# Transformer block: attention, convolution and squared-ReLU feed-forward with seven-product matrix multiplication

A Trainium2 kernel in Tile, and a series of changes to it. Each change is traced through the code, then its result is given.

The kernel normalises 1056 token columns, runs attention and convolution branches, projects the joined result through `w_out`, and keeps the residual rows in `x2`. The up projection then walks sixteen 256-column passes `p`, and the down projection walks chunks of four passes; both replace a 2 × 2 block product by seven products, with operands split into a high and a low part. TensorE accumulates in `psF` tiles, ScalarE writes the high parts, VectorE writes the low parts and the block sums, and DMA moves weights and stores intermediate results in `ud`. Buffers are slots of tagged pools such as `act[0]`, `act[1]`, `q2`, `wq` and `bigp`: a tile takes a slot at its first write and returns it after its last access, tiles of one tag are first written in code order, and data dependencies order everything else.

## The inputs

The reference program's inputs, by name, type and shape:

~~~text
x_prompt: float32 [1, 1024, 1024]
x_sample: float32 [1, 32, 1024]
cache_k: float32 [1, 1, 1024, 4, 128]
cache_v: float32 [1, 1, 1024, 4, 128]
state_conv: float32 [1, 1, 30, 512]
rel_bias: float32 [32, 4]
ln1_g: float32 [1, 1024]
w_in: float32 [1, 1024, 2560]
lambda_q1: float32 [1, 64]
lambda_k1: float32 [1, 64]
lambda_q2: float32 [1, 64]
lambda_k2: float32 [1, 64]
subln_g: float32 [1, 128]
w_dw: float32 [1, 31, 512]
b_dw: float32 [1, 512]
conv_ln_g: float32 [1, 512]
conv_ln_b: float32 [1, 512]
w_out: float32 [1, 1024, 1024]
ln2_g: float32 [1, 1024]
w_up: float32 [1, 1024, 4096]
w_down: float32 [1, 4096, 1024]
ln_f_g: float32 [1024]
~~~

## The kernel

This version passes the check below. Parts that the changes do not touch are left out, as marked.

~~~python
from collections import deque
from contextlib import ExitStack
import concourse.bass as bass
import concourse.tile as tile
from concourse import mybir
from concourse._compat import with_exitstack
F32 = mybir.dt.float32
F32R = mybir.dt.float32r
AF = mybir.ActivationFunctionType
ALU = mybir.AluOpType
AX = mybir.AxisListType
P = 128
D = 1024
KC = D // P
NT = 1024
NS = 32
TOK = NT + NS
H = 4
HD = 64
VD = 128
WB = 512
DFF = 4096
CW = 31
PAD = CW - 1
EPS = 1e-6
BIG = 1e30
LAM_INIT = 0.2
HT, GW = TOK // 2, TOK // 4
GRP = ((0, 256), (256, 272), (528, 272), (800, 256))
TT = [(P * j, P) for j in range(8)] + [(NT, NS)]
XSET = ((0, 1), (2, 3, 4), (5, 6), (7, 8))
AGRP = ((0, 384), (384, 384), (768, 288))
ORDER, ATT_RATE = "a0b1cd23", 3
LN_RATE, LN_AT, TAIL_RATE = 2, 69, 1
C_ID, C_SC, C_M, C_CUT, C_J, C_OH, C_SS, C_END = 0, 128, 192, 194, 0, 128, 512, 640
@with_exitstack
def hybrid_step(ctx: ExitStack, tc: tile.TileContext, t):
    nc = tc.nc
    PS = bass.MemoryType.PSUM
    cp = ctx.enter_context(tc.tile_pool(name="cp", bufs=1))
    bigp = ctx.enter_context(tc.tile_pool(name="bigp", bufs=8))
    tTp = ctx.enter_context(tc.tile_pool(name="tTp", bufs=2))
    act = [ctx.enter_context(tc.tile_pool(name=f"act{i}", bufs=4)) for i in range(2)]
    pps = ExitStack()
    psS = pps.enter_context(tc.tile_pool(name="psS", bufs=2, space=PS))
    psM = pps.enter_context(tc.tile_pool(name="psM", bufs=2, space=PS))
    psT = pps.enter_context(tc.tile_pool(name="psT", bufs=2, space=PS))
    dram = ctx.enter_context(tc.tile_pool(name="dram", bufs=1, space=bass.MemoryType.DRAM))
# ... lines 49 to 52 left out
    def split(pool, raw, kc, n, eng=None):
        hi = pool.tile([P, kc, n], F32R, tag="whi", name="whi")
        nc.scalar.activation(hi[:], raw, AF.Copy)
        lo = pool.tile([P, kc, n], F32R, tag="wlo", name="wlo")
        (eng or nc.vector).tensor_tensor(lo[:], raw, hi[:].bitcast(F32), ALU.subtract)
        return hi, lo
    def load_block(w, c0, ks=range(KC), eng=None, early=False):
        r = {}
        rp, rt = (tTp, "tT") if early else (rawp, "raw")
        for q in range(0, len(ks), 4):
            kk = ks[q : q + 4]
            n = len(kk)
            raw = rp.tile([P, 4, P], F32, tag=rt, name="raw")
            dma(raw[:, :n], w[P * kk[0] : P * kk[0] + P * n, c0 : c0 + P].rearrange("(c p) n -> p c n", p=P))
            hi, lo = split(wp, raw[:, :n], n, P, eng)
            for c, k in enumerate(kk):
                r[k] = (hi[:, c, :], lo[:, c, :])
        return r
    def products(out, w, ks, cols, xh, xl, k_outer=False):
        seq = [(a, b, k) for a, b in ((0, xh), (0, xl), (1, xh)) for k in ks]
        if k_outer:
            seq.sort(key=lambda e: ks.index(e[2]))
        for i, (a, b, k) in enumerate(seq):
            nc.tensor.matmul(out, w[k][a][:, cols], b[k], start=i == 0, stop=i == len(seq) - 1)
    bg = deque()
    def tick(n):
        for _ in range(n):
            if bg:
                bg.popleft()()
    cst = cp.tile([P, C_CUT], F32, tag="cst", name="cst")
    mhalf = cp.tile([P, 4], F32, tag="mhalf", name="mhalf")
    ones = cp.tile([P, 1], F32, tag="ones", name="ones")
# ... lines 85 to 87 left out
    def act_tiles(nm):
        return [
            [[act[th].tile([P, 4, HT], F32R, tag="q", name=f"{nm}{p}{kh}{th}") for th in range(2)] for kh in range(2)]
            for p in "hl"
        ]
    def act_groups(hi, lo):
        return [
            [[a[k // 4][c0 // HT][:, k % 4, c0 % HT : c0 % HT + n] for k in range(KC)] for a in (hi, lo)]
            for c0, n in GRP
        ]
    def act_cols(a, k, c0, n):
        r = []
        for th in range(2):
            b0, b1 = max(c0, HT * th), min(c0 + n, HT * th + HT)
            if b0 < b1:
                r.append((a[k // 4][th][:, k % 4, b0 - HT * th : b1 - HT * th], b0 - c0, b1 - b0))
        return r
    x2 = [None] * KC
    ph1 = ExitStack()
    accp = ph1.enter_context(tc.tile_pool(name="accp", bufs=1))
    up_ = ph1.enter_context(tc.tile_pool(name="up", bufs=2))
    w4 = ph1.enter_context(tc.tile_pool(name="w4", bufs=5))
    w2 = ph1.enter_context(tc.tile_pool(name="w2", bufs=4))
    vp = ph1.enter_context(tc.tile_pool(name="vp", bufs=2))
    ldp = ph1.enter_context(tc.tile_pool(name="ldp", bufs=2))
    stp = ph1.enter_context(tc.tile_pool(name="stp", bufs=2))
    d0p = ph1.enter_context(tc.tile_pool(name="d0p", bufs=1))
    rawp = ph1.enter_context(tc.tile_pool(name="rawp", bufs=2))
    wp = ph1.enter_context(tc.tile_pool(name="wp", bufs=4))
    sm = ph1.enter_context(tc.tile_pool(name="sm", bufs=4))
    def small_params():
        cs2 = tTp.tile([P, C_END], F32, tag="tT", name="cs2")
        dma(cs2[:], t["cst2"])
        rows = tTp.tile([P, 640], F32, tag="tT", name="rows")
# ... lines 122 to 127 left out
        st = ldp.tile([P, WB], F32, tag="ld", name="st")
        dma(st[0:PAD, :], t["state_conv"][0, 0])
        ps = psT.tile([P, 512], F32, tag="tp", name="pprm")
# ... lines 131 to 134 left out
        pcol = cp.tile([P, 21], F32, tag="pcol", name="pcol")
# ... lines 136 to 138 left out
        wdw = cp.tile([P, 4, 48], F32, tag="wdw", name="wdw")
# ... lines 140 to 144 left out
        st2 = cp.tile([P, 4, 32], F32, tag="st2", name="st2")
# ... lines 146 to 148 left out
        lq = w2.tile([P, 4, HD], F32, tag="w2", name="lq")
        for i, nm in enumerate(("lambda_q1", "lambda_k1", "lambda_q2", "lambda_k2")):
            dma(lq[:, i, :], t[nm].broadcast_to([P, HD]))
        ld = sm.tile([P, 4], F32, tag="ld", name="ld", bufs=1)
# ... lines 153 to 157 left out
        neglam = cp.tile([P, 2], F32, tag="neglam", name="neglam")
# ... lines 159 to 163 left out
        rb = sm.tile([32, H], F32, tag="rb", name="rb", bufs=1)
        dma(rb[:], t["rel_bias"])
        pb = psT.tile([P, 512], F32, tag="tp", name="pbv")
        nc.tensor.matmul(pb[0:H, 0:384], rb[:], cs2[0:32, C_OH : C_OH + 384], start=True, stop=True)
        bv = w2.tile([H, 384], F32, tag="w2", name="bv")
        nc.vector.tensor_copy(bv[:], pb[0:H, 0:384])
        bvd = dram.tile([H, 384], F32, tag="bvd", name="bvd")
        dma(bvd[:], bv[:])
        hk = w4.tile([P, H, 256], F32, tag="w4", name="hk")
        hs = w2.tile([64, 2, 160], F32, tag="w2", name="hs")
# ... lines 174 to 179 left out
        nbd = dram.tile([H, P, 256], F32, tag="nbd", name="nbd")
        for h2 in range(2):
            pn = psT.tile([P, 512], F32, tag="tp", name="pn")
# ... lines 183 to 186 left out
            nb = w2.tile([P, 2, 256], F32, tag="w2", name="nb")
# ... lines 188 to 190 left out
        pn = psT.tile([P, 512], F32, tag="tp", name="pn2")
# ... lines 192 to 194 left out
        sb = w2.tile([P, 2, 160], F32, tag="w2", name="sb")
        nc.vector.tensor_copy(sb[:].rearrange("p h k -> p (h k)"), pn[:, 0:320])
        sbd = dram.tile([P, 2, 160], F32, tag="sbd", name="sbd")
# ... lines 198 to 202 left out
    def x_load(j):
        c0, n = TT[j]
        xts[j] = w4.tile([P, D], F32, tag="w4", name="xt")
        dma(xts[j][:n], x_p[c0 : c0 + n] if n == P else x_s)
    XT = []
    xTd = dram.tile([P, KC, TOK], F32, tag="xTd", name="xTd")
    rss = {}
    def x_stat(j):
        c0, n = TT[j]
        ss = sm.tile([P, 1], F32, tag="ss", name="ss")
        if j < 2:
            nc.vector.tensor_tensor_reduce(
                ac[:n, j % 4, 0:D], xts[j][:n], xts[j][:n], 1.0, 0.0, ALU.mult, ALU.add, ss[:n]
            )
        else:
            nc.scalar.activation(ac[:n, j % 4, 0:D], xts[j][:n], AF.Square, accum_out=ss[:n])
        rss[j] = sm.tile([P, 1], F32, tag="rs", name="rs")
        nc.vector.tensor_scalar(rss[j][:n], ss[:n], 1.0 / D, EPS, ALU.mult, ALU.add)
        nc.gpsimd.tensor_tensor(rss[j][:n], rss[j][:n], mhalf[:n, 0:1], ALU.pow)
    def x_group(g):
# ... lines 223 to 225 left out
        for k in range(0, KC, 2):
            ps = psS.tile([P, 2, 512], F32, tag="S", name="pst")
# ... lines 228 to 233 left out
            for kk in range(2):
                if g == 0:
                    XT.append(bigp.tile([P, TOK], F32, tag="big", name="xT"))
                nc.scalar.activation(XT[k + kk][:, c0 : c0 + w], ps[:, kk, 0:w], AF.Copy)
        pr = psT.tile([P, 512], F32, tag="tp", name="prx")
# ... lines 239 to 243 left out
        for k in range(KC):
            hf = w2.tile([P, 512], F32, tag="w2", name="hfx")[:, 0:w]
# ... lines 246 to 259 left out
    def dense(w, kind, ix, g, k_outer=False):
        c0, n = GRP[g]
        pt = psM.tile([P, 512], F32, tag="mm", name="pm")
        ps = pt[:, 0:n]
        products(ps, w, range(KC), slice(0, P), *hx[g], k_outer=k_outer)
        if kind == "b":
            if g == 0:
                u2s[ix] = up_.tile([P, 1116], F32, tag="u2", name="u2")
# ... lines 268 to 280 left out
        elif kind == "q":
            if g == 0:
                kq["q", ix] = kq_tiles()
                qbs[ix] = vp.tile([P, 2, NS], F32, tag="qb", name="qb", bufs=3)
# ... lines 285 to 295 left out
        else:
            if g == 0:
                tT[kind, ix] = tTp.tile([P, TOK], F32, tag="tT", name="tT")
            nc.scalar.activation(tT[kind, ix][:, c0 : c0 + n], ps, AF.Copy)
    def natural(src, ps, half):
        for s in range(4):
            c0 = 512 * half + P * s
            nc.tensor.transpose(ps[:, P * s : P * s + P], src[:, c0 : c0 + P], ident)
    def kq_tiles():
        return [bigp.tile([P, TOK], F32R, tag="big", name=nm) for nm in ("kqh", "kql")]
    def kq_split(src):
        hi, lo = kq_tiles()
        nc.scalar.activation(hi[:, 0:NT], src[:, 0:NT], AF.Copy)
        nc.vector.tensor_tensor(lo[:, 0:NT], src[:, 0:NT], hi[:, 0:NT].bitcast(F32), ALU.subtract)
        return hi, lo
    late = deque()
    def k_out(ix, kT, half):
        ps = psM.tile([P, 512], F32, tag="mm", name="pk")
        st = stp.tile([P, 4, P], F32, tag="st", name="stk")
        if half < 2:
            natural(kT, ps, half)
            nc.scalar.activation(st[:].rearrange("p j d -> p (j d)"), ps[:], AF.Copy)
            dma(t["o_k_prompt"][0, 0, 512 * half : 512 * half + 512, ix, :].rearrange("(j p) d -> p j d", p=P), st[:])
        else:
            nc.tensor.transpose(ps[0:NS, 0:P], kT[:, NT:TOK], ident)
            nc.scalar.activation(st[0:NS, 0, :], ps[0:NS, 0:P], AF.Copy)
            dma(t["o_k_sample"][0, 0, :, ix, :], st[0:NS, 0, :])
    def dense_end(kind, ix):
        if kind == "a":
# ... lines 325 to 327 left out
            ps = psM.tile([P, 512], F32, tag="mm", name="pco")
            nc.tensor.transpose(ps[0:PAD, 0:P], u2[:, 1024:1054], ident)
            nc.tensor.transpose(ps[0:PAD, P : 2 * P], u2[:, 1086:1116], ident)
            co = stp.tile([32, 256], F32, tag="st", name="co")
# ... lines 332 to 343 left out
        elif kind == "k":
            kT = tT.pop(("k", ix))
            kq["k", ix] = kq_split(kT)
            kns[ix] = vp.tile([P, NS], F32, tag="kns", name="kns", bufs=3)
            nc.vector.tensor_copy(kns[ix][:], kT[:, NT:TOK])
            late.extend([lambda half=half: k_out(ix, kT, half) for half in range(3)])
        elif kind == "v":
            vT = tT.pop(("v", ix))
            nbs[ix] = vp.tile([P, 256], F32, tag="nb", name="nb")
            dma(nbs[ix][:], nbd[ix])
            Vh[ix] = vp.tile([P, 8, P], F32, tag="V", name="V")
            for half in range(2):
                ps = psM.tile([P, 512], F32, tag="mm", name="pv")
                natural(vT, ps, half)
                nc.scalar.activation(Vh[ix][:, 4 * half : 4 * half + 4, :], ps[:].rearrange("p (j d) -> p j d", j=4), AF.Copy)
            ps = psM.tile([P, 512], F32, tag="mm", name="pv2")
            nc.tensor.transpose(ps[0:NS, 0:P], vT[:, NT:TOK], ident)
            vn[ix] = vp.tile([NS, P], F32, tag="vn", name="vn")
# ... lines 362 to 364 left out
    NY, NE = 543, 558
    d0s = {}
    def conv_step(cb, j):
# ... lines 368 to 374 left out
        elif j == 16:
            d0s[cb] = d0p.tile([P, NE], F32, tag="d0", name="d0")
# ... lines 377 to 390 left out
    def ln_tile(j):
        c0, n = TT[j]
        a0 = c0 if n == P else 1054
        ps = psM.tile([P, 4, P], F32, tag="mm", name="pln")
        for cb in (3, 2, 1, 0):
            nc.tensor.transpose(ps[:n, cb, :], acc[cb][:, a0 : a0 + n], ident)
        yn[j] = ac[:, :, c0 : c0 + P] if n == P else up_.tile([P, 4, P], F32, tag="u2", name="yn")
        y = yn[j]
        nc.scalar.activation(y[:n], ps[:n], AF.Copy)
        st = sm.tile([P, 6], F32, tag="st6", name="st6")
        nc.vector.bn_stats(st[:n], y[:n])
        mv = sm.tile([P, 2], F32, tag="mv", name="mv")
        nc.vector.bn_aggr(mv[:n], st[:n])
        rs = sm.tile([P, 2], F32, tag="rsl", name="rsl")
# ... lines 405 to 408 left out
    def ln_back(g, cb):
        c0, w = AGRP[g]
        ps = psM.tile([P, 512], F32, tag="mm", name="plb")
        for j in range(3 * g, 3 * g + 3):
            t0, n = TT[j]
            nc.tensor.transpose(ps[:, t0 - c0 : t0 - c0 + n], yn[j][:n, cb, :], ident[:n, :n])
        th = stp.tile([P, 384], F32, tag="st", name="thc")
        gs, bs = pcol[:, 4 + cb : 5 + cb], pcol[:, 8 + cb : 9 + cb]
        nc.scalar.activation(th[:, :w], ps[:, :w], AF.Tanh, scale=gs, bias=bs)
        z2 = acc[cb][:, c0 : c0 + w]
        nc.scalar.activation(z2, ps[:, :w], AF.Identity, scale=gs, bias=bs)
        nc.vector.scalar_tensor_tensor(z2, th[:, :w], 1.0, z2, ALU.add, ALU.mult)
    def to_cat(kc, c0, n, src):
        for (hi, o, m), (lo, _, _) in zip(act_cols(cath, kc, c0, n), act_cols(catl, kc, c0, n)):
            nc.scalar.activation(hi, src[:, o : o + m], AF.Copy)
            nc.vector.tensor_tensor(lo, src[:, o : o + m], hi.bitcast(F32), ALU.subtract)
    spilled = {}
    pend = []
    ascr = dram.tile([P, 2, H, TOK], F32, tag="ascr", name="ascr")
    def att_scores(h, i, s0):
# ... lines 429 to 432 left out
        mn = sm.tile([P, 4], F32, tag="mn", name="mn")
        s1 = sm.tile([P, 2], F32, tag="s1", name="s1")
        if i < 4:
            st = psS.tile([P, 2, 512], F32, tag="S", name="ps")
            sc = [st[:, m, 0:nk] for m in range(2)]
        else:
            sc = [psS.tile([P, 1024], F32, tag="S", name="ps")[:, 0:nk] for m in range(2)]
# ... lines 440 to 451 left out
        for m in range(2):
# ... lines 453 to 458 left out
            if i >= 4 or m == 0:
                pt = w4.tile([P, 1024], F32, tag="w4", name="p")
# ... lines 461 to 470 left out
    def att_values(h, i, a, o, ss):
        nb_ = i + 1
        aT = w4.tile([P, 1024], F32, tag="w4", name="aT") if i >= 4 else w2.tile([P, 512], F32, tag="w2", name="aT")
        for j0 in range(0, nb_, 4):
            j1 = min(nb_, j0 + 4)
            ps = psT.tile([P, 512], F32, tag="tp", name="pat")
# ... lines 477 to 479 left out
        po = psT.tile([P, P], F32, tag="tp", name="po")
# ... lines 481 to 484 left out
    def sub_norm(h, g, o, ss, n, nb_, s0, gc):
        rs = sm.tile([P, 3], F32, tag="rsq" if s0 is not None else "rss", name="rsq", bufs=2)
        if s0 is None:
            nc.vector.tensor_scalar(rs[:n, :nb_], ss[:n, :nb_], 1.0 / VD, EPS, ALU.mult, ALU.add)
        else:
            nc.vector.scalar_tensor_tensor(rs[:, :nb_], s0[:, :nb_], EPS, s0[:, :nb_], ALU.mult, ALU.mult)
            nc.vector.scalar_tensor_tensor(rs[:, :nb_], ss[:, :nb_], 1.0 / VD, rs[:, :nb_], ALU.mult, ALU.add)
        nc.gpsimd.tensor_tensor(rs[:n, :nb_], rs[:n, :nb_], mhalf[:n, :nb_], ALU.pow)
        nc.vector.tensor_tensor(
            o[:n, :nb_, :], o[:n, :nb_, :], rs[:n, :nb_].unsqueeze(2).to_broadcast([n, nb_, P]), ALU.mult
        )
        return lambda: sub_norm_out(h, g, o, n, nb_, s0, gc)
    def sub_norm_out(h, g, o, n, nb_, s0, gc):
        ps = psT.tile([P, 512], F32, tag="tp", name="pot")
# ... lines 499 to 504 left out
        for hc, sl, c, m in parts:
            c0, src = AGRP[g][0] + c, ps[:, sl]
            if cath is None:
                his = [(w2.tile([P, 384], F32R, tag="w2", name="ahi")[:, 0:m], 0, m)]
                los = [(w2.tile([P, 384], F32R, tag="w2", name="alo")[:, 0:m], 0, m)]
# ... lines 510 to 543 left out
    def sample_scores(pr, half, hh):
        ck = t["cache_k"][0, 0]
        if half == 0 and hh == 0:
            ssc[pr] = w4.tile([P, TOK], F32, tag="w4", name="psm")
        h = 2 * pr + hh
        kn = ldp.tile([P, 4, P], F32, tag="ld", name="kn")
        dma(kn[:], ck[512 * half : 512 * half + 512, h, :].rearrange("(j p) d -> p j d", p=P))
        pk = psT.tile([P, 512], F32, tag="tp", name="pkc")
        for s in range(4):
            nc.tensor.transpose(pk[:, P * s : P * s + P], kn[:, s, :], ident)
        kc = w2.tile([P, 512], F32, tag="w2", name="kc")
        nc.scalar.activation(kc[:], pk[:], AF.Copy)
        r = slice(64 * hh, 64 * hh + 64)
        ps = psT.tile([P, 512], F32, tag="tp", name="pss")
# ... lines 558 to 560 left out
    def sample_softmax(pr):
        p = ssc.pop(pr)
        pn = psT.tile([P, 512], F32, tag="tp", name="psn")
# ... lines 564 to 567 left out
        sb = ldp.tile([P, 160], F32, tag="ld", name="sb")
        dma(sb[:], sbd[:, pr, :])
        mn = sm.tile([P, 1], F32, tag="mns", name="mns", bufs=1)
# ... lines 571 to 573 left out
        s = sm.tile([P, 4], F32, tag="ssm", name="ssm", bufs=1)
        nc.scalar.activation(p[:], p[:], AF.Exp, bias=mn[:, 0:1], scale=-1.0, accum_out=s[:, 0:1])
        nc.vector.reciprocal(s[:, 3:4], s[:, 0:1])
        misc = w2.tile([P, 384], F32, tag="w2", name="misc")
# ... lines 578 to 580 left out
    def sample_combine(pr):
        p, misc, cf = sat[pr]
        pt = psT.tile([P, 512], F32, tag="tp", name="pst2")
        for j in range(8):
            nc.tensor.matmul(pt[:, 64 * j : 64 * j + 64], p[:, P * j : P * j + P], cf, start=True, stop=True)
        aT = w2.tile([P, 512], F32, tag="w2", name="aTs")
        nc.scalar.activation(aT[:], pt[:], AF.Copy)
        sat[pr] = aT, misc
        pt2 = psT.tile([P, 512], F32, tag="tp", name="pst3")
        nc.tensor.matmul(pt2[0:NS, 0:64], p[:, 1024:TOK], cf, start=True, stop=True)
        nc.scalar.activation(misc[0:NS, 64:128], pt2[0:NS, 0:64], AF.Copy)
    sss = {}
    def sample_values(pr, hh):
# ... lines 594 to 597 left out
        if hh == 0:
            sss[pr] = sm.tile([P, 3], F32, tag="sss", name="sss", bufs=1)
        ss = sss[pr]
        h = 2 * pr + hh
        po = psT.tile([P, P], F32, tag="tp", name="pso")
        for half in range(2):
            vc = ldp.tile([P, 4, P], F32, tag="ld", name="vc")
# ... lines 605 to 618 left out
    def resid(ob):
        if ob in (4, 5):
            x2[ob] = tTp.tile([P, TOK], F32, tag="tT", name="x2")
        else:
            x2[ob] = bigp.tile([P, TOK], F32, tag="big", name="x2")
        dma(x2[ob][:], xTd[:, ob, :])
# ... lines 625 to 627 left out
    def scores(h, i):
        g = i // 3
        if i % 3 == 0:
            s0s[h, g] = sm.tile([P, 3], F32, tag="s0", name="s0")
        cur[h, i] = att_scores(h, i, s0s[h, g][:, i % 3 : i % 3 + 1])
    def unit(h, i):
# ... lines 634 to 638 left out
        if i % 3 == 0:
            os_[h, g] = (
                w2.tile([P, 3, P], F32, tag="w2", name="o"), sm.tile([P, 3], F32, tag="ssq", name="ssq")
# ... lines 642 to 647 left out
    def flush():
        while pend:
            pend.pop(0)()
    def att_tick(n):
        for _ in range(n):
            if att:
                att.popleft()()
            if smp:
                smp.popleft()()
# ... lines 657 to 663 left out
    ac = accp.tile([P, 4, 1088], F32, tag="acc", name="ac")
# ... lines 665 to 667 left out
    g1r = stp.tile([KC, P], F32, tag="st", name="g1r")
# ... lines 669 to 671 left out
    pg = psT.tile([P, 512], F32, tag="tp", name="pg")
    nc.tensor.transpose(pg[:, 0:KC], g1r[:], ident[0:KC, 0:KC])
    g1c = cp.tile([P, KC], F32, tag="g1c", name="g1c")
# ... lines 675 to 693 left out
    for n in range(2, len(blocks)):
# ... lines 695 to 716 left out
        if kind == "q" and ix % 2:
            for half in range(2):
                for hh in range(2):
                    smp.append(lambda pr=ix // 2, half=half, hh=hh: sample_scores(pr, half, hh))
    cath, catl = act_tiles("cat")
    cx = act_groups(cath, catl)
    for th in range(2):
        for cb in range(4):
            bg.append(lambda cb=cb, th=th: to_cat(4 + cb, HT * th, HT, acc[cb][:, HT * th : HT * th + HT]))
    def out_part(ob, w, ks, gs=range(4), k_outer=True):
        for g in gs:
            c0, n = GRP[g]
            pt = psM.tile([P, 512], F32, tag="mm", name="pm")
            products(pt[:, 0:n], w, ks, slice(0, P), *cx[g], k_outer=k_outer)
            xs = x2[ob][:, c0 : c0 + n]
            nc.vector.tensor_tensor(xs, pt[:, 0:n], xs, ALU.add)
    while len(att) > 7:
        att_tick(1)
        tick(TAIL_RATE)
    flush()
    from_scratch()
    PARTS = [0, 1], [4, 5, 6, 7], [2, 3]
    def part(i, ob):
        out_part(ob, load_block(w_out, P * ob, PARTS[i], eng=nc.gpsimd), PARTS[i])
    for o2 in range(0, 6, 2):
        w = {}
        for ob in (o2, o2 + 1):
            resid(ob)
            w[ob] = load_block(w_out, P * ob, PARTS[0], eng=nc.gpsimd)
        for gs in ((0, 1), (2, 3)):
            for ob in (o2, o2 + 1):
                out_part(ob, w[ob], PARTS[0], gs)
    tick(len(bg))
    while att or smp:
        att_tick(1)
    flush()
# ... lines 753 to 759 left out
    sm2 = ctx.enter_context(tc.tile_pool(name="sm2", bufs=2, side="right"))
    ph2 = ExitStack()
    wq = ctx.enter_context(tc.tile_pool(name="wq", bufs=14, reuse_waits="tile"))
    q2 = ctx.enter_context(tc.tile_pool(name="q2", bufs=8, reuse_waits="tile"))
    def quad(pool, nm, dt=F32):
        return pool.tile([P, 4, HT], dt, tag="q", name=nm)
    def split_to(raw, hi, lo):
        nc.scalar.activation(hi, raw, AF.Copy)
        nc.vector.tensor_tensor(lo, raw, hi.bitcast(F32), ALU.subtract)
        return hi, lo
    def w_tile(nm, dt=F32R):
        return wq.tile([P, 4, P], dt, tag="w", name=nm)
    def w_raw(w, r0, c0, n=4):
        raw = w_tile("wraw", F32)[:, 0:n, :]
        dma(raw, w[r0 : r0 + P * n, c0 : c0 + P].rearrange("(c p) n -> p c n", p=P))
        return raw
    def w_split(raw):
        if raw.shape[1] == 2:
            both = w_tile("wboth")
            return split_to(raw, both[:, 0:2, :], both[:, 2:4, :])
        return split_to(raw, w_tile("whi")[:], w_tile("wlo")[:])
    B = [[quad(q2, f"B{kh}{th}") for th in range(2)] for kh in range(2)]
    Bs = [[quad(q2, f"B{kh}0{p}", F32R) for p in "hl"] for kh in range(2)]
    def rows_in(ob, c0, n):
        xs = x2[ob][:, c0 : c0 + n]
        kh, k, th, s = ob // 4, ob % 4, c0 // HT, slice(c0 % HT, c0 % HT + n)
        nc.scalar.activation(B[kh][th][:, k, s], xs, AF.Copy, scale=pcol[:, 12 + ob : 13 + ob])
        if th == 0:
            split_to(B[kh][0][:, k, s], Bs[kh][0][:, k, s], Bs[kh][1][:, k, s])
    T = {}
    def b_sums(g, which, k0, n):
        if not T:
            for i in (1, 2, 4):
                T[i] = quad(act[i // 4], f"T{i}")
        s = slice(GRP[g][0] - HT, GRP[g][0] - HT + GRP[g][1])
        k = slice(k0, k0 + n)
        sub = lambda o, a, b: nc.vector.tensor_tensor(o[:, k, s], a[:, k, s], b[:, k, s], ALU.subtract)
        if 1 in which:
            sub(T[1], B[0][1], B[0][0])
        if 2 in which:
            sub(T[2], B[1][1], T[1])
            sub(B[0][1], B[1][1], B[0][1])
            sub(T[4], B[1][0], T[2])
# ... lines 803 to 812 left out
    x2d = dram.tile([P, KC, TOK], F32, tag="x2d", name="x2d")
    def spill(th):
        for ob in (0, 1, 2, 3, 6, 7, 4, 5):
            dma(x2d[:, ob, HT * th : HT * th + HT], x2[ob][:, HT * th : HT * th + HT])
    ups_a = {}
    def up_a(p):
        ups_a[p] = [w_split(w_raw(w_up, 512 * kh, 256 * p)) for kh in range(2)]
    for c0, n in GRP:
        for ob in range(3):
            rows_in(ob, c0, n)
    SUMS = {3: [((1,), 0, 4)], 5: [((2,), 0, 2)], 6: [((2,), 2, 1)], 7: [((2,), 3, 1)]}
    for g in range(4):
        for ob in range(3, KC):
            ps = psM.tile([P, 512], F32, tag="mm", name="pw")
            c0, w = GRP[g]
            v = ps[:, 0:w]
            products(v, wo[ob], PARTS[2] if ob < 6 else [4, 5, 6, 7, 0, 1, 2, 3], slice(0, P), *cx[g])
            xs = x2[ob][:, c0 : c0 + w]
            nc.vector.tensor_tensor(xs, v, xs, ALU.add)
            rows_in(ob, c0, w)
            if g > 1 and ob in SUMS:
                for a in SUMS[ob]:
                    b_sums(g, *a)
# ... lines 836 to 839 left out
    pps.close()
    psF = ctx.enter_context(tc.tile_pool(name="psF", bufs=4, space=PS, reuse_waits="tile"))
    NP_, NPRE = DFF // 256, 5
    ud = dram.tile([7, NP_, P, HT], F32, tag="ud", name="ud")
    def acc_tile():
        return psF.tile([P, 2, 512], F32, tag="f", name="pf")
    def mm1(out, w, b, c0, n, first):
        seq = [(w[i], b[j], k) for i, j in ((0, 0), (0, 1), (1, 0)) for k in range(4)]
        for i, (wi, bj, k) in enumerate(seq):
            nc.tensor.matmul(
                out, wi[:, k, :], bj[:, k, c0 : c0 + n],
                start=first and i == 0, stop=i == len(seq) - 1, skip_group_check=not first,
            )
    def mm(ps, w, b, first):
        for hb in range(2):
            mm1(ps[:, hb, 0:GW], w, b, GW * hb, GW, first)
        return ps[:, :, 0:GW]
    def halves(x):
        return x.rearrange("p (b n) -> p b n", b=2)
    def relu2(dst, src):
        nc.scalar.activation(dst, src, AF.Relu)
        nc.scalar.activation(dst, dst, AF.Square)
    praw = {}
    def up_load(p, pool):
        praw[p] = pool.tile([P, 4, HT], F32, tag="q", name="praw").rearrange("p k n -> p (k n)")[:, 0:2048].rearrange(
            "p (k n) -> p k n", k=8
        )
        dma(praw[p], w_up[:, 256 * p : 256 * p + 256].rearrange("(k p) n -> p k n", p=P))
    def up_parts(p):
        raw = praw.pop(p)
        a11, a12, a21, a22 = [raw[:, 4 * kh : 4 * kh + 4, P * m : P * m + P] for m in range(2) for kh in range(2)]
        s1, s3 = a21, []
        tt = nc.vector.tensor_tensor
        def part(i):
            if i == 6:
                s3.append(w_tile("s3", F32)[:])
                tt(s3[0], a11, a21, ALU.subtract)
                tt(s1, a21, a22, ALU.add)
                tt(a11, s1, a11, ALU.subtract)
            if i == 3:
                tt(a12, a12, a11, ALU.subtract)
            return {1: a11, 6: a11, 2: a12, 7: s3 and s3[0], 5: s1, 4: a22, 3: a12}[i]
        return part
    def up_s(p, first):
        part = up_parts(p)
        r = {i: w_split(part(i)) for i in ((1, 6, 2, 7, 5, 3, 4) if first else (6, 7, 5, 3, 4))}
        if first:
            ups_a[p] = [r[1], r[2]]
        return [r[i] for i in (6, 7, 5, 3, 4)]
    BX = {n: tuple(x[:] for x in Bs[n - 1]) for n in (1, 2)}
    slot0 = {}
    def store(p, j, t, n=2):
        dma(ud[j : j + n, p].rearrange("j p n -> p j n"), t[:, 0:n, :])
    def up_p1(p):
        ps = acc_tile()
        v = mm(ps, ups_a[p][0], BX[1], True)
        t = slot0[p] = bigp.tile([P, 2, HT], F32, tag="big", name="o0")
        nc.scalar.activation(halves(t[:, 1, :]), v, AF.Copy)
        return ps
    def up_p2(p, ps, u11=None):
        u11 = halves(slot0[p][:, 0, :] if u11 is None else u11)
        nc.scalar.activation(u11, mm(ps, ups_a.pop(p)[1], BX[2], False), AF.Relu)
        nc.scalar.activation(u11, u11, AF.Square)
    def up_steps(p, ws, ps1):
        t0 = slot0.pop(p)
        u11, p1 = t0[:, 0, :], t0[:, 1, :]
        t1 = bigp.tile([P, 2, HT], F32, tag="big", name="o1")
        c12, c22 = t1[:, 0, :], t1[:, 1, :]
        t2 = bigp.tile([P, 2, HT], F32, tag="big", name="o2")
        c21 = t2[:, 0, :]
        add = lambda o, ps, b: nc.vector.tensor_tensor(halves(o), ps, halves(b), ALU.add)
        sub = lambda o, a, b: nc.vector.tensor_tensor(o, a, b, ALU.subtract)
        add(c12, mm(acc_tile(), ws[0], BX[6], True), p1)
        yield
        if ps1 is not None:
            up_p2(p, ps1, u11)
            yield
        pc = acc_tile()
        add(c22, mm(pc, ws[1], BX[7], True), c12)
        yield
        pd = acc_tile()
        add(c22, mm(pd, ws[2], BX[5], True), c22)
        relu2(c22, c22)
        yield
        pre = t2[:, 1, :]
        add(pre, mm(pd, ws[3], BX[3], False), c12)
        relu2(pre, pre)
        t3 = o3q[:, 2 * (p % 2), :] if p >= NP_ - 2 else tTp.tile([P, HT], F32, tag="tT", name="o3")[:]
        sub(p1, pre, u11)
        sub(t3, c22, p1)
        store(p, 0, t0)
        dma(ud[6, p], t3)
        yield
        add(c21, mm(pc, ws[4], BX[4], False), c12)
        sub(c12, c22, pre)
        store(p, 2, t1)
        relu2(c21, c21)
        sub(pre, c21, t3)
        store(p, 4, t2)
    def to_x(n):
        raw, ph, pl = {
            6: (T[2], act[1], act[1]), 7: (B[0][1], act[1], act[0]), 5: (T[1], act[0], q2), 4: (T[4], q2, act[0]),
            3: (B[1][1], act[0], q2),
        }[n]
        BX[n] = split_to(raw[:], quad(ph, f"X{n}h", F32R)[:], quad(pl, f"X{n}l", F32R)[:])
    pend = deque()
    for p in range(NPRE):
        ps = up_p1(p)
        pend.append((p, ps))
        if len(pend) > 2:
            up_p2(*pend.popleft())
        if p == 0:
            spill(1)
            to_x(6)
            to_x(7)
        if p + 1 < NPRE:
            up_a(p + 1)
        if p == 1:
            to_x(5)
        if p == 2:
            to_x(4)
            to_x(3)
    up_load(0, q2)
    up_load(1, act[1])
    nxt = up_s(0, False)
    while pend:
        up_p2(*pend.popleft())
    for p in range(NP_ - 2):
        ws = nxt
        ps1 = up_p1(p) if p >= NPRE else None
        up_load(p + 2, (q2, act[1])[p % 2])
        if p + 1 < NP_ - 2:
# ... lines 972 to 974 left out
    UVAR = {1: 0, 2: 4, 6: 6, 7: 2, 4: 5, 5: 1, 3: 3}
    ops_u, raw_u = {}, {}
    def u_load(c, i, pool=act[0]):
        raw_u[c, i] = quad(pool, "du")[:]
        dma(raw_u[c, i], ud[UVAR[i], 4 * c : 4 * c + 4].rearrange("k p n -> p k n"))
    def u_split(c, i):
        ops_u[c, i] = split_to(raw_u.pop((c, i)), quad(q2, "dh", F32R)[:], quad(q2, "dl", F32R)[:])
    last = [NP_ - 2, NP_ - 1]
    o3q = quad(q2, "o3q")
    u_load(0, 1, q2)
    u_split(0, 1)
    u_load(0, 2, q2)
    by = {}
    raws = [up_parts(p) for p in last]
# ... lines 989 to 993 left out
    steps = [up_steps(p, [by[p, i] for i in (6, 7, 5, 3, 4)], ps1) for p, ps1 in [(p, up_p1(p)) for p in last]]
    while steps:
        steps = [s for s in steps if next(s, steps) is not steps]
    ph2.close()
    phd = ExitStack()
    lnp = phd.enter_context(tc.tile_pool(name="lnp", bufs=1, reuse_waits="tile"))
    wd = w_down.rearrange("(a s p) n -> s p a n", s=2, p=P)
    NCH = NP_ // 4
    xa = [bigp.tile([P, 2, HT], F32, tag="big", name="xa") for _ in range(KC)]
    a2t = [tTp.tile([P, 2, HT], F32, tag="tT", name="a2") for _ in range(2)]
    a2 = [a2t[m // 2][:, m % 2, :] for m in range(4)]
    ACC = {2: a2}
    for nm, kh, th in ((1, 0, 0), (5, 0, 1), (3, 1, 0), (4, 1, 1)):
        ACC[nm] = [xa[4 * kh + m][:, th, :] for m in range(4)]
    FT = [(P * j, P) for j in range(4)] + [(4 * P, HT - 4 * P)]
    FT += [(HT, 91), (HT + 91, 91), (HT + 182, 90), (HT + 272, P), (HT + 400, P)]
    rs2 = sm2.tile([P, len(FT)], F32, tag="rs2", name="rs2", bufs=1)
    vb = lnp.tile([P, TOK], F32, tag="vb", name="vb")
    rsd = dram.tile([1, TOK], F32, tag="rsd", name="rsd")
    def squares(kh, th):
        x = xq.pop((kh, th))
        v = vb[:, HT * th : HT * th + HT]
        nc.scalar.activation(x[:], x[:], AF.Square)
        nc.vector.tensor_tensor(x[:, 0:2, :], x[:, 0:2, :], x[:, 2:4, :], ALU.add)
        if kh:
            nc.vector.tensor_tensor(v, v, x[:, 0, :], ALU.add)
            nc.vector.tensor_tensor(v, v, x[:, 1, :], ALU.add)
        else:
            nc.vector.tensor_tensor(v, x[:, 0, :], x[:, 1, :], ALU.add)
    def row_stat():
        for th in range(2):
            ps = acc_tile()
            for hb in range(2):
                c0 = HT * th + GW * hb
                nc.tensor.matmul(ps[0:1, hb, 0:GW], ones[:], vb[:, c0 : c0 + GW], start=True, stop=True)
            v = vb[0:1, HT * th : HT * th + HT]
            nc.vector.tensor_scalar(halves(v), ps[0:1, :, 0:GW], 1.0 / D, EPS, ALU.mult, ALU.add)
        dma(rsd[:], vb[0:1, :])
    def row_scales():
        dma(vb[:], rsd[:].broadcast_to([P, TOK]))
        nc.gpsimd.memset(rs2[:], 1.0)
        for j, (c0, n) in enumerate(FT):
            dma(rs2[0:n, j : j + 1], rsd[:, c0 : c0 + n].rearrange("o n -> n o"))
        nc.vector.reciprocal(rs2[:], rs2[:])
    xq = {}
    def residual_load(kh, th):
        xq[kh, th] = quad(act[0], "xq")
        dma(xq[kh, th][:], x2d[:, 4 * kh : 4 * kh + 4, HT * th : HT * th + HT])
    def residual(kh, th):
        x = xq.pop((kh, th))
        v = vb[:, HT * th : HT * th + HT].unsqueeze(1).to_broadcast([P, 4, HT])
        nc.vector.tensor_tensor(x[:], x[:], v, ALU.mult)
        for m in range(4):
            a = xa[4 * kh + m][:, th, :]
            nc.vector.tensor_tensor(a, a, x[:, m, :], ALU.add)
    raws, sums = {}, {}
    def d_a(c, i):
        s, dh = ((0, 0), (1, 0), (0, 1), (1, 1))[i]
        raws[c, i] = quad(act[1], "da")[:, :, 0:512]
        dma(raws[c, i], wd[s][:, 4 * c : 4 * c + 4, 512 * dh : 512 * dh + 512])
    PRODS = (1, 2, 6, 7, 4, 5, 3)
    def w_of(c, i):
        if i in (1, 2):
            return raws[c, i - 1]
        if i == 6:
            a11, a12, a21, a22 = [raws[c, j] for j in range(4)]
            s1 = sums[c, 5] = quad(act[0], "ds1")[:, :, 0:512]
            nc.vector.tensor_tensor(s1, a21, a22, ALU.add)
            nc.vector.tensor_tensor(a11, s1, a11, ALU.subtract)
            nc.vector.tensor_tensor(a21, a22, a11, ALU.subtract)
            nc.vector.tensor_tensor(a12, a12, a11, ALU.subtract)
            sums[c, 6], sums[c, 7], sums[c, 3], sums[c, 4] = a11, a21, a12, a22
        return sums[c, i]
    def w_prep(c, i):
        raw = w_of(c, i)
        return [w_split(raw[:, :, P * m : P * m + P]) for m in range(4)]
    def add(o, ps):
        nc.vector.tensor_tensor(o, ps, o, ALU.add)
    fin = deque()
    def fin_step():
        if fin:
            fin.popleft()()
    began = set()
    held = {}
    last5 = []
    LAST = ((0, 272, (5, 6, 7)), (272, 256, (8, 9)))
    def d_run(c, i, w):
        end = c == NCH - 1
        u = ops_u.pop((c, i))
        if end and i == 5:
            last5[:] = w, u
            return
        if end and i == 3:
            for c0, n, tiles in LAST:
                for a, wu in ((4, last5), (5, (w, u))):
                    for m in range(4):
                        if a == 4 and m % 2 == 0:
                            held[m] = held[m + 1] = acc_tile()
                        ps = held[m][:, m % 2, 0:n]
                        mm1(ps, wu[0][m], wu[1], c0, n, a == 4)
                        add(ACC[a][m][:, c0 : c0 + n], ps)
                        fin_step()
                fin.extend([lambda j=j: final(j) for j in tiles])
            return
        second = i in (2, 4, 3)
        for m in range(4):
            ps = held.pop(m) if second else acc_tile()
            if i in (1, 7, 5):
                held[m] = ps
            v = mm(ps, w[m], u, not second)
            a = {1: 2, 2: 1, 6: 2, 7: 4, 4: 3, 5: 4, 3: 5}[i]
            if (a, m) in began:
                add(halves(ACC[a][m]), v)
            else:
                began.add((a, m))
                nc.scalar.activation(halves(ACC[a][m]), v, AF.Copy)
            if end and i in (6, 7, 4):
                o = ACC[{6: 3, 7: 4, 4: 5}[i]][m]
                nc.vector.tensor_tensor(o, o, a2[m], ALU.add)
        if end and i == 4:
            fin.extend([lambda j=j: final(j) for j in range(5)])
    def final(j):
        c0, n = FT[j]
        th = c0 // HT
        ps = psF.tile([P, KC, P], F32, tag="f", name="pfin")
        for k in (4, 5, 6, 7, 0, 1, 2, 3):
            nc.tensor.transpose(ps[:n, k, :], xa[k][:, th, c0 - HT * th : c0 - HT * th + n], ident)
        y = quad(act[j % 2], "y").rearrange("p k n -> p (k n)")[:n, 0:D]
        f = ps[:n].rearrange("p k d -> p (k d)")
        ss = sm2.tile([P, 1], F32, tag="ssf", name="ssf", bufs=5)[:n]
        r = rs2[:n, j : j + 1]
        nc.scalar.activation(y, f, AF.Square, scale=r, accum_out=ss)
        nc.vector.tensor_scalar(ss, ss, 1.0 / D, EPS, ALU.mult, ALU.add)
        nc.gpsimd.tensor_tensor(ss, ss, mhalf[:n, 0:1], ALU.pow)
        nc.vector.tensor_tensor(ss, ss, r, ALU.mult)
        nc.vector.scalar_tensor_tensor(y, f, ss, lnfb[:n], ALU.mult, ALU.mult)
        m = max(0, min(n, NT - c0))
        if m:
            dma(t["o_y_prompt"][0, c0 : c0 + m], y[0:m])
        if m < n:
            dma(t["o_y_sample"][0], y[m:n])
    seq = [(c, i) for c in range(NCH) for i in PRODS]
    loads = deque()
    for c in range(NCH):
        loads.extend([
            [("a", c, 0)] + [("u", c, 1)] * (c > 0), [("a", c, 1)] + [("u", c, 2)] * (c > 0), [("a", c, 2), ("a", c, 3), ("u", c, 6)],
            [("u", c, 7)], [("u", c, 4)], [("u", c, 5)], [("u", c, 3)],
        ])
    def load_step():
        if loads:
            for k, c, i in loads.popleft():
                (d_a if k == "a" else u_load)(c, i)
    SQR = {(0, 6): (0, 0), (0, 4): (1, 0), (0, 3): (0, 1), (1, 2): (1, 1)}
    STAT = 1, 6
    RES = {(1, 5): (0, 0), (2, 2): (1, 0), (2, 4): (0, 1), (2, 3): (1, 1)}
# ... lines 1149 to 1151 left out
    for n, (c, i) in enumerate(seq):
        w = nw
        load_step()
        if n + 1 < len(seq):
            u_split(*seq[n + 1])
            nw = w_prep(*seq[n + 1])
        if (c, i) in SQR:
            residual_load(*SQR[c, i])
        if (c, i) in RES:
            residual_load(*RES[c, i])
        if (c, i) == (NCH - 1, 4):
            lnfb = quad(act[1], "lnfb").rearrange("p k n -> p (k n)")[:, 0:D]
            dma(lnfb, t["ln_f_g"].unsqueeze(0).broadcast_to([P, D]))
        d_run(c, i, w)
        if (c, i) in SQR:
            squares(*SQR[c, i])
        if (c, i) == STAT:
            row_stat()
            row_scales()
        if (c, i) in RES:
            residual(*RES[c, i])
    while fin:
        fin_step()
    phd.close()
_INS = ["x_prompt", "x_sample", "cache_k", "cache_v", "state_conv", "rel_bias", "ln1_g", "w_in",
        "lambda_q1", "lambda_k1", "lambda_q2", "lambda_k2", "subln_g", "w_dw", "b_dw", "conv_ln_g",
        "conv_ln_b", "w_out", "ln2_g", "w_up", "w_down", "ln_f_g"]
_OUTS = [
# ... lines 1180 to 1183 left out
def _bucket(rel):
    n = abs(rel)
    if n < 8:
        b = n
    else:
        b = 8 + sum(n >= s for s in (12, 16, 23, 32, 46, 64, 91))
    return b + (16 if rel > 0 else 0)
# ... lines 1191 to 1207 left out
def kernel(**inputs):
# ... lines 1209 to 1215 left out
    for name in _INS:
        a = _np.ascontiguousarray(inputs[name])
        arrays[f"in_{name}"] = a
        t[name] = nc.dram_tensor(f"in_{name}", a.shape, _mybir.dt.from_np(a.dtype), kind="ExternalInput").ap()
    for name, a in _constants().items():
        arrays[f"in_{name}"] = a
        t[name] = nc.dram_tensor(f"in_{name}", a.shape, F32, kind="ExternalInput").ap()
    for name, shape in _OUTS:
        t[name] = nc.dram_tensor(name, shape, F32, kind="ExternalOutput").ap()
# ... lines 1225 to 1229 left out
~~~

## The check

Each version is built for the chip and then run in the instruction-level simulator with its race detector on. The run must end, and the outputs must be finite and agree with the reference within bounds. A version can fail by a data race (a PSUM bank conflict among them), a semaphore race, a deadlock, NaN or inf, wrong values, a read of memory that it has not written, or a refusal by the build. The simulator fills memory that was never written with NaN and refuses most reads of bytes that still belong to an earlier tile. Tile gives a tile its slot at its first write; tiles of one tag take their slots in the order in which the code first writes them, while other ready work may be reordered; a deadlock over slots is found when the kernel is built.

## Change 1, to the kernel above

~~~diff
--- before.py
+++ after.py
@@ -761,6 +761,8 @@
     ph2 = ExitStack()
     wq = ctx.enter_context(tc.tile_pool(name="wq", bufs=14, reuse_waits="tile"))
     q2 = ctx.enter_context(tc.tile_pool(name="q2", bufs=8, reuse_waits="tile"))
+    sqp = ph2.enter_context(tc.tile_pool(name="sqp", bufs=2, reuse_waits="tile"))
+    ssacc = bigp.tile([P, TOK], F32, tag="big", name="ssacc")
     def quad(pool, nm, dt=F32):
         return pool.tile([P, 4, HT], dt, tag="q", name=nm)
     def split_to(raw, hi, lo):
@@ -782,6 +784,12 @@
     Bs = [[quad(q2, f"B{kh}0{p}", F32R) for p in "hl"] for kh in range(2)]
     def rows_in(ob, c0, n):
         xs = x2[ob][:, c0 : c0 + n]
+        if ob == 0:
+            nc.scalar.activation(ssacc[:, c0 : c0 + n], xs, AF.Square)
+        else:
+            sq = sqp.tile([P, 272], F32, tag="sq", name="sq2")[:, 0:n]
+            nc.scalar.activation(sq, xs, AF.Square)
+            nc.gpsimd.tensor_tensor(ssacc[:, c0 : c0 + n], ssacc[:, c0 : c0 + n], sq, ALU.add)
         kh, k, th, s = ob // 4, ob % 4, c0 // HT, slice(c0 % HT, c0 % HT + n)
         nc.scalar.activation(B[kh][th][:, k, s], xs, AF.Copy, scale=pcol[:, 12 + ob : 13 + ob])
         if th == 0:
@@ -790,7 +798,7 @@
     def b_sums(g, which, k0, n):
         if not T:
             for i in (1, 2, 4):
-                T[i] = quad(act[i // 4], f"T{i}")
+                T[i] = quad(act[0], f"T{i}")
         s = slice(GRP[g][0] - HT, GRP[g][0] - HT + GRP[g][1])
         k = slice(k0, k0 + n)
         sub = lambda o, a, b: nc.vector.tensor_tensor(o[:, k, s], a[:, k, s], b[:, k, s], ALU.subtract)
@@ -936,18 +944,28 @@
         relu2(c21, c21)
         sub(pre, c21, t3)
         store(p, 4, t2)
+    rsd = dram.tile([1, TOK], F32, tag="rsd", name="rsd")
+    def row_stat():
+        v = bigp.tile([P, 2, HT], F32, tag="big", name="vrow")
+        for th in range(2):
+            ps = acc_tile()
+            for hb in range(2):
+                c0 = HT * th + GW * hb
+                nc.tensor.matmul(ps[0:1, hb, 0:GW], ones[:], ssacc[:, c0 : c0 + GW], start=True, stop=True)
+            nc.vector.tensor_scalar(halves(v[0:1, th, :]), ps[0:1, :, 0:GW], 1.0 / D, EPS, ALU.mult, ALU.add)
+        dma(rsd[:], v[0:1].rearrange("p b n -> p (b n)"))
     def to_x(n):
         raw, ph, pl = {
-            6: (T[2], act[1], act[1]), 7: (B[0][1], act[1], act[0]), 5: (T[1], act[0], q2), 4: (T[4], q2, act[0]),
-            3: (B[1][1], act[0], q2),
+            6: (T[2], act[1], act[1]), 7: (B[0][1], act[1], act[1]), 5: (T[1], act[0], q2), 4: (T[4], act[0], act[0]),
+            3: (B[1][1], q2, q2),
         }[n]
         BX[n] = split_to(raw[:], quad(ph, f"X{n}h", F32R)[:], quad(pl, f"X{n}l", F32R)[:])
-    pend = deque()
+    pend1 = None
     for p in range(NPRE):
         ps = up_p1(p)
-        pend.append((p, ps))
-        if len(pend) > 2:
-            up_p2(*pend.popleft())
+        if pend1:
+            up_p2(*pend1)
+        pend1 = p, ps
         if p == 0:
             spill(1)
             to_x(6)
@@ -956,18 +974,20 @@
             up_a(p + 1)
         if p == 1:
             to_x(5)
+            up_load(0, q2)
+            up_load(2, q2)
         if p == 2:
             to_x(4)
-            to_x(3)
-    up_load(0, q2)
-    up_load(1, act[1])
+    up_load(1, act[0])
     nxt = up_s(0, False)
-    while pend:
-        up_p2(*pend.popleft())
+    up_p2(*pend1)
+    to_x(3)
+    row_stat()
     for p in range(NP_ - 2):
         ws = nxt
         ps1 = up_p1(p) if p >= NPRE else None
-        up_load(p + 2, (q2, act[1])[p % 2])
+        if p:
+            up_load(p + 2, (q2, act[0])[p % 2])
         if p + 1 < NP_ - 2:
             nxt = up_s(p + 1, p + 1 >= NPRE)
         for _ in up_steps(p, ws, ps1):
@@ -1009,26 +1029,6 @@
     FT += [(HT, 91), (HT + 91, 91), (HT + 182, 90), (HT + 272, P), (HT + 400, P)]
     rs2 = sm2.tile([P, len(FT)], F32, tag="rs2", name="rs2", bufs=1)
     vb = lnp.tile([P, TOK], F32, tag="vb", name="vb")
-    rsd = dram.tile([1, TOK], F32, tag="rsd", name="rsd")
-    def squares(kh, th):
-        x = xq.pop((kh, th))
-        v = vb[:, HT * th : HT * th + HT]
-        nc.scalar.activation(x[:], x[:], AF.Square)
-        nc.vector.tensor_tensor(x[:, 0:2, :], x[:, 0:2, :], x[:, 2:4, :], ALU.add)
-        if kh:
-            nc.vector.tensor_tensor(v, v, x[:, 0, :], ALU.add)
-            nc.vector.tensor_tensor(v, v, x[:, 1, :], ALU.add)
-        else:
-            nc.vector.tensor_tensor(v, x[:, 0, :], x[:, 1, :], ALU.add)
-    def row_stat():
-        for th in range(2):
-            ps = acc_tile()
-            for hb in range(2):
-                c0 = HT * th + GW * hb
-                nc.tensor.matmul(ps[0:1, hb, 0:GW], ones[:], vb[:, c0 : c0 + GW], start=True, stop=True)
-            v = vb[0:1, HT * th : HT * th + HT]
-            nc.vector.tensor_scalar(halves(v), ps[0:1, :, 0:GW], 1.0 / D, EPS, ALU.mult, ALU.add)
-        dma(rsd[:], vb[0:1, :])
     def row_scales():
         dma(vb[:], rsd[:].broadcast_to([P, TOK]))
         nc.gpsimd.memset(rs2[:], 1.0)
@@ -1143,9 +1143,7 @@
         if loads:
             for k, c, i in loads.popleft():
                 (d_a if k == "a" else u_load)(c, i)
-    SQR = {(0, 6): (0, 0), (0, 4): (1, 0), (0, 3): (0, 1), (1, 2): (1, 1)}
-    STAT = 1, 6
-    RES = {(1, 5): (0, 0), (2, 2): (1, 0), (2, 4): (0, 1), (2, 3): (1, 1)}
+    RES = {(1, 2): (0, 0), (1, 4): (1, 0), (2, 2): (0, 1), (2, 4): (1, 1)}
     load_step()
     load_step()
     nw = w_prep(*seq[0])
@@ -1155,19 +1153,14 @@
         if n + 1 < len(seq):
             u_split(*seq[n + 1])
             nw = w_prep(*seq[n + 1])
-        if (c, i) in SQR:
-            residual_load(*SQR[c, i])
+        if (c, i) == (0, 3):
+            row_scales()
         if (c, i) in RES:
             residual_load(*RES[c, i])
         if (c, i) == (NCH - 1, 4):
             lnfb = quad(act[1], "lnfb").rearrange("p k n -> p (k n)")[:, 0:D]
             dma(lnfb, t["ln_f_g"].unsqueeze(0).broadcast_to([P, D]))
         d_run(c, i, w)
-        if (c, i) in SQR:
-            squares(*SQR[c, i])
-        if (c, i) == STAT:
-            row_stat()
-            row_scales()
         if (c, i) in RES:
             residual(*RES[c, i])
     while fin:
~~~

The change accumulates squares into `ssacc` inside `rows_in`, moves `row_stat` ahead of the up-projection loop, re-homes the `T` and `to_x` tiles, loads `praw[2]` early, and keeps one pending `up_p2`. Two things are to be checked: whether `q2`'s eight slots can supply `X3h` and `X3l` in first-write order beside `praw[2]`, and whether `ssacc` and `vrow` fit in `bigp` alongside live tiles.

`q2` begins with four `Bs` and four `B` tiles. `X5l`, `praw[0]` and `praw[2]` take the three slots of `B[0][0]`, `B[1][0]` and `B[0][1]`; `X3h` takes `praw[0]`'s after `up_s(0)`. The instruction that writes `X3l` still reads `B[1][1]`, and `Bs` and `X5l` are read up to pass 15. `X3l` must wait until `up_s(2)` has used `praw[2]`.

`up_s(2)` writes five weight pairs into `wq`. Product 3 of pass 0 reads `X3l`, so its pair and `pd` stay. In tag "big", `o2` of pass 0, first written in code by `add(pre, mm(pd, ws[3], BX[3], False), c12)`, precedes `o1` of pass 1. Pass 1 stops at `c12`, keeping pairs 3 and 4 and three `psF` tiles. With `psF` at 4 of 4, pass 2 frees nothing. `wq` holds 2 + 4 + 8 = 14; the fifth pair finds no slot, so `praw[2]` never leaves.

In `bigp`, six `x2` tiles and `ssacc` make seven; later five `o0`, `ssacc` and `vrow` make seven. That place fits.

Verdict: it deadlocks.

Result: the version deadlocked.

~~~text
DeadlockException: Deadlock detected!
Tile da_10425 (needed by I-10426, InstDMACopy from kernel.py::1053) is waiting for a slot of tag 'q' of pool 'act1' (bufs=4); all of that tag's slots are held by X6h_6663, X6l_6664, X7h_6667, X7l_6668.
Tile X3l_6997 (needed by I-6999, InstTensorTensor from kernel.py::770) is waiting for a slot of tag 'q' of pool 'q2' (bufs=8); all of that tag's slots are held by B00h_6077, B00l_6078, B10h_6079, B10l_6080, B11_6076, X3h_6996, X5l_6749, praw_6754.
Tile praw_7524 (needed by I-7525, InstDMACopy from kernel.py::875) is waiting for a slot of tag 'q' of pool 'act0' (bufs=4); all of that tag's slots are held by X4h_6821, X4l_6822, X5h_6748, praw_7180.
[cut]
~~~

## Change 2, to the kernel above

~~~diff
--- before.py
+++ after.py
@@ -761,6 +761,8 @@
     ph2 = ExitStack()
     wq = ctx.enter_context(tc.tile_pool(name="wq", bufs=14, reuse_waits="tile"))
     q2 = ctx.enter_context(tc.tile_pool(name="q2", bufs=8, reuse_waits="tile"))
+    sqp = ph2.enter_context(tc.tile_pool(name="sqp", bufs=2, reuse_waits="tile"))
+    ssacc = bigp.tile([P, TOK], F32, tag="big", name="ssacc")
     def quad(pool, nm, dt=F32):
         return pool.tile([P, 4, HT], dt, tag="q", name=nm)
     def split_to(raw, hi, lo):
@@ -782,6 +784,12 @@
     Bs = [[quad(q2, f"B{kh}0{p}", F32R) for p in "hl"] for kh in range(2)]
     def rows_in(ob, c0, n):
         xs = x2[ob][:, c0 : c0 + n]
+        if ob == 0:
+            nc.scalar.activation(ssacc[:, c0 : c0 + n], xs, AF.Square)
+        else:
+            sq = sqp.tile([P, 272], F32, tag="sq", name="sq2")[:, 0:n]
+            nc.scalar.activation(sq, xs, AF.Square)
+            nc.gpsimd.tensor_tensor(ssacc[:, c0 : c0 + n], ssacc[:, c0 : c0 + n], sq, ALU.add)
         kh, k, th, s = ob // 4, ob % 4, c0 // HT, slice(c0 % HT, c0 % HT + n)
         nc.scalar.activation(B[kh][th][:, k, s], xs, AF.Copy, scale=pcol[:, 12 + ob : 13 + ob])
         if th == 0:
@@ -790,7 +798,7 @@
     def b_sums(g, which, k0, n):
         if not T:
             for i in (1, 2, 4):
-                T[i] = quad(act[i // 4], f"T{i}")
+                T[i] = quad(act[0], f"T{i}")
         s = slice(GRP[g][0] - HT, GRP[g][0] - HT + GRP[g][1])
         k = slice(k0, k0 + n)
         sub = lambda o, a, b: nc.vector.tensor_tensor(o[:, k, s], a[:, k, s], b[:, k, s], ALU.subtract)
@@ -936,18 +944,28 @@
         relu2(c21, c21)
         sub(pre, c21, t3)
         store(p, 4, t2)
+    rsd = dram.tile([1, TOK], F32, tag="rsd", name="rsd")
+    def row_stat():
+        v = bigp.tile([P, 2, HT], F32, tag="big", name="vrow")
+        for th in range(2):
+            ps = acc_tile()
+            for hb in range(2):
+                c0 = HT * th + GW * hb
+                nc.tensor.matmul(ps[0:1, hb, 0:GW], ones[:], ssacc[:, c0 : c0 + GW], start=True, stop=True)
+            nc.vector.tensor_scalar(halves(v[0:1, th, :]), ps[0:1, :, 0:GW], 1.0 / D, EPS, ALU.mult, ALU.add)
+        dma(rsd[:], v[0:1].rearrange("p b n -> p (b n)"))
     def to_x(n):
         raw, ph, pl = {
-            6: (T[2], act[1], act[1]), 7: (B[0][1], act[1], act[0]), 5: (T[1], act[0], q2), 4: (T[4], q2, act[0]),
-            3: (B[1][1], act[0], q2),
+            6: (T[2], act[1], act[1]), 7: (B[0][1], act[1], act[1]), 5: (T[1], act[0], q2), 4: (T[4], q2, q2),
+            3: (B[1][1], q2, q2),
         }[n]
         BX[n] = split_to(raw[:], quad(ph, f"X{n}h", F32R)[:], quad(pl, f"X{n}l", F32R)[:])
-    pend = deque()
+    pend1 = None
     for p in range(NPRE):
         ps = up_p1(p)
-        pend.append((p, ps))
-        if len(pend) > 2:
-            up_p2(*pend.popleft())
+        if pend1:
+            up_p2(*pend1)
+        pend1 = p, ps
         if p == 0:
             spill(1)
             to_x(6)
@@ -956,14 +974,13 @@
             up_a(p + 1)
         if p == 1:
             to_x(5)
-        if p == 2:
-            to_x(4)
-            to_x(3)
-    up_load(0, q2)
-    up_load(1, act[1])
+            for pp, pool in ((0, q2), (2, q2), (1, act[0])):
+                up_load(pp, pool)
+    to_x(3)
+    to_x(4)
     nxt = up_s(0, False)
-    while pend:
-        up_p2(*pend.popleft())
+    up_p2(*pend1)
+    row_stat()
     for p in range(NP_ - 2):
         ws = nxt
         ps1 = up_p1(p) if p >= NPRE else None
@@ -1009,26 +1026,6 @@
     FT += [(HT, 91), (HT + 91, 91), (HT + 182, 90), (HT + 272, P), (HT + 400, P)]
     rs2 = sm2.tile([P, len(FT)], F32, tag="rs2", name="rs2", bufs=1)
     vb = lnp.tile([P, TOK], F32, tag="vb", name="vb")
-    rsd = dram.tile([1, TOK], F32, tag="rsd", name="rsd")
-    def squares(kh, th):
-        x = xq.pop((kh, th))
-        v = vb[:, HT * th : HT * th + HT]
-        nc.scalar.activation(x[:], x[:], AF.Square)
-        nc.vector.tensor_tensor(x[:, 0:2, :], x[:, 0:2, :], x[:, 2:4, :], ALU.add)
-        if kh:
-            nc.vector.tensor_tensor(v, v, x[:, 0, :], ALU.add)
-            nc.vector.tensor_tensor(v, v, x[:, 1, :], ALU.add)
-        else:
-            nc.vector.tensor_tensor(v, x[:, 0, :], x[:, 1, :], ALU.add)
-    def row_stat():
-        for th in range(2):
-            ps = acc_tile()
-            for hb in range(2):
-                c0 = HT * th + GW * hb
-                nc.tensor.matmul(ps[0:1, hb, 0:GW], ones[:], vb[:, c0 : c0 + GW], start=True, stop=True)
-            v = vb[0:1, HT * th : HT * th + HT]
-            nc.vector.tensor_scalar(halves(v), ps[0:1, :, 0:GW], 1.0 / D, EPS, ALU.mult, ALU.add)
-        dma(rsd[:], vb[0:1, :])
     def row_scales():
         dma(vb[:], rsd[:].broadcast_to([P, TOK]))
         nc.gpsimd.memset(rs2[:], 1.0)
@@ -1143,9 +1140,7 @@
         if loads:
             for k, c, i in loads.popleft():
                 (d_a if k == "a" else u_load)(c, i)
-    SQR = {(0, 6): (0, 0), (0, 4): (1, 0), (0, 3): (0, 1), (1, 2): (1, 1)}
-    STAT = 1, 6
-    RES = {(1, 5): (0, 0), (2, 2): (1, 0), (2, 4): (0, 1), (2, 3): (1, 1)}
+    RES = {(1, 2): (0, 0), (1, 4): (1, 0), (2, 2): (0, 1), (2, 4): (1, 1)}
     load_step()
     load_step()
     nw = w_prep(*seq[0])
@@ -1155,19 +1150,14 @@
         if n + 1 < len(seq):
             u_split(*seq[n + 1])
             nw = w_prep(*seq[n + 1])
-        if (c, i) in SQR:
-            residual_load(*SQR[c, i])
+        if (c, i) == (0, 3):
+            row_scales()
         if (c, i) in RES:
             residual_load(*RES[c, i])
         if (c, i) == (NCH - 1, 4):
             lnfb = quad(act[1], "lnfb").rearrange("p k n -> p (k n)")[:, 0:D]
             dma(lnfb, t["ln_f_g"].unsqueeze(0).broadcast_to([P, D]))
         d_run(c, i, w)
-        if (c, i) in SQR:
-            squares(*SQR[c, i])
-        if (c, i) == STAT:
-            row_stat()
-            row_scales()
         if (c, i) in RES:
             residual(*RES[c, i])
     while fin:
~~~

The change accumulates squares into `ssacc` inside `rows_in`, computes `row_stat` earlier, re-homes the `T` and `to_x` tiles, and hoists loads of `praw` 0 to 2. Two things are to be checked: whether `q2` and `act[1]` can give every `X` tile and each later `up_load` a slot without a circular wait, and whether `ssacc` holds all eight blocks' squares when `row_stat` reads it.

`q2` has eight slots. `Bs` keeps four, since `up_p1` and `up_p2` read them up to pass 15. `to_x` also puts `X5l`, `X3h`, `X3l`, `X4h` and `X4l` there, and `up_steps` reads each of them up to pass 15. That is 4 + 5 = 9 tiles, and `X4l`, written last, finds no slot.

In `act[1]`, `X6h`, `X6l`, `X7h` and `X7l` fill all four slots up to pass 15, yet `up_load(p + 2, (q2, act[1])[p % 2])` asks for a fifth at `p = 1`. Pass 15 needs `praw[15]`, which follows `praw[3]` in that pool. So `X4l` and `praw[3]` wait for pass 15, and pass 15 waits for them. Loading `praw[2]` again at `p = 0` leaves the hoisted tile unread, and the new tile comes behind `X4l` in `q2`.

For each column group, `rows_in` writes `ssacc` at `ob == 0` and adds seven squares for the other blocks, all ahead of `row_stat` in the code, whose matmuls depend on those writes. That place holds.

Verdict: it deadlocks.

Result: the version deadlocked.

~~~text
DeadlockException: Deadlock detected!
Tile praw_7182 (needed by I-7183, InstDMACopy from kernel.py::875) is waiting for a slot of tag 'q' of pool 'act1' (bufs=4); all of that tag's slots are held by X6h_6663, X6l_6664, X7h_6667, X7l_6668.
Tile X4l_6946 (needed by I-6948, InstTensorTensor from kernel.py::770) is waiting for a slot of tag 'q' of pool 'q2' (bufs=8); all of that tag's slots are held by B00h_6077, B00l_6078, B10h_6079, B10l_6080, X3h_6941, X3l_6942, X4h_6945, X5l_6749.
If the tiles on a line above must be live at the same time, raise bufs= for their tag or give some of them another tag.
  line 1215, in kernel: with _tile.TileContext(nc, schedule_with_timeline_sim=True) as tc:
~~~

## Change 3, to the kernel above

~~~diff
--- before.py
+++ after.py
@@ -1107,11 +1107,14 @@
             else:
                 began.add((a, m))
                 nc.scalar.activation(halves(ACC[a][m]), v, AF.Copy)
+            if end and i == 5:
+                add(halves(ACC[5][m]), v)
+                fin_step()
             if end and i in (6, 7, 4):
                 o = ACC[{6: 3, 7: 4, 4: 5}[i]][m]
                 nc.vector.tensor_tensor(o, o, a2[m], ALU.add)
         if end and i == 4:
-            fin.extend([lambda j=j: final(j) for j in range(5)])
+            fin.extend([lambda: None] + [lambda j=j: final(j) for j in range(5)])
     def final(j):
         c0, n = FT[j]
         th = c0 // HT
@@ -1120,7 +1123,7 @@
             nc.tensor.transpose(ps[:n, k, :], xa[k][:, th, c0 - HT * th : c0 - HT * th + n], ident)
         y = quad(act[j % 2], "y").rearrange("p k n -> p (k n)")[:n, 0:D]
         f = ps[:n].rearrange("p k d -> p (k d)")
-        ss = sm2.tile([P, 1], F32, tag="ssf", name="ssf", bufs=5)[:n]
+        ss = sm2.tile([P, 2], F32, tag="ssf", name="ssf")[:n, 0:1]
         r = rs2[:n, j : j + 1]
         nc.scalar.activation(y, f, AF.Square, scale=r, accum_out=ss)
         nc.vector.tensor_scalar(ss, ss, 1.0 / D, EPS, ALU.mult, ALU.add)
@@ -1136,7 +1139,7 @@
     loads = deque()
     for c in range(NCH):
         loads.extend([
-            [("a", c, 0)] + [("u", c, 1)] * (c > 0), [("a", c, 1)] + [("u", c, 2)] * (c > 0), [("a", c, 2), ("a", c, 3), ("u", c, 6)],
+            [("a", c, 0), ("u", c, 1)], [("a", c, 1), ("u", c, 2)], [("a", c, 2), ("a", c, 3), ("u", c, 6)],
             [("u", c, 7)], [("u", c, 4)], [("u", c, 5)], [("u", c, 3)],
         ])
     def load_step():
~~~

The change adds an `ACC[5]` update in `d_run`, prepends an empty `fin` entry, gives `ssf` the pool's default buffering, and loads chunk 0's first two operands in `loads`. Two things are to be checked: whether the last chunk adds each product to `ACC[5]` exactly once, and whether the extra `u_load` tiles obtain and release `act[0]` slots while `u_split` still reads correct data.

In `d_run`, the first `if end and i == 5:` stores `last5[:] = w, u` and returns ahead of the product loop, so the added block is never reached. `ACC[5]` still receives `a2[m]` once at `i == 4`, and in `LAST` one `add` per `m` for columns 0 to 272 and one for 272 to 528. Each column is counted once.

The empty entry makes `fin` six long. The first `LAST` range calls `fin_step()` 2 × 4 = 8 times, so `final(0)` to `final(4)` still run there, on `th` 0 columns that `ACC[4]` and `ACC[5]` do not cover. With two `ssf` slots, the `ss` of `final(j + 2)` waits for the last multiply of `final(j)`, which needs nothing later.

`u_split(0, 1)` has already run, so the new tile for (0, 1) has a DMA write and no reader, and its slot returns after that write. Both tiles for (0, 2) hold `ud[4, 0:4]`, the rows that `u_split` wants. The new tiles wait in `act[0]` for `X` tiles whose readers, the last `up_steps`, need neither; the one for (0, 2) returns after `u_split(0, 2)`.

Verdict: it passes the check.

Result: the version passed the check.

## Change 4, to the kernel above

~~~diff
--- before.py
+++ after.py
@@ -790,7 +790,7 @@
     def b_sums(g, which, k0, n):
         if not T:
             for i in (1, 2, 4):
-                T[i] = quad(act[i // 4], f"T{i}")
+                T[i] = quad(act[0], f"T{i}")
         s = slice(GRP[g][0] - HT, GRP[g][0] - HT + GRP[g][1])
         k = slice(k0, k0 + n)
         sub = lambda o, a, b: nc.vector.tensor_tensor(o[:, k, s], a[:, k, s], b[:, k, s], ALU.subtract)
~~~

The change allocates `T[4]` from `act[0]` instead of `act[1]`, so all three `T` tiles share one pool. Two things are to be checked: whether `act[0]`'s four slots come free in first-write order for `X7l`, `X5h`, `X4l` and `X3h` as `T` tiles are last read, and whether the `cath` and `catl` tiles in `act[0]` are finished with before `b_sums` writes `T[4]`.

`T[1]`, `T[2]` and `T[4]` take three slots of `act[0]` in that order, and `X7l` takes the fourth at `p == 0`. `to_x(6)`, called just before, makes the last read of `T[2]`, so `X5h` gets that slot at `p == 1`. `to_x(5)` makes the last read of `T[1]`, which gives `X4l` its slot at `p == 2`. The instruction that writes `X4l` is the last reader of `T[4]`, and `X3h` comes after it. Each wait points to an earlier instruction, and the pool ends at 4 of 4.

`act_tiles` puts four cat tiles with `th` 0 in `act[0]`. `act_groups` selects by `c0 // HT` with `HT` = 528, so among the group products only those of groups 0 and 1, starting at 0 and 256, read them. `b_sums` is called only for `g > 1`, and `T[4]` is first written at `g` = 2, `ob` = 5. The products of groups 0 and 1 read no `T` tile, so they finish and return the slots. In `act[1]`, `X6h`, `X6l`, `X7h` and one odd `praw` make four.

Verdict: it passes the check.

Result: the version passed the check.
